# A change to a kernel

A Trainium2 kernel in raw Bass. Each change is traced through the code before it is run; then its result is given, and at the end why.

## The inputs

From the reference program:

~~~python
D_MODEL = 2048
BATCH = 1
SEQ = 256
DEPTH = 2
MIX_WIDTH = D_MODEL
HEAD_DIM = 128
ATTN_WIDTH = MIX_WIDTH // 2
N_HEADS = ATTN_WIDTH // HEAD_DIM
POOL_WIDTH = MIX_WIDTH - ATTN_WIDTH
POOL_WINDOWS = (2, 4, 8, 16)
N_POOL_GROUPS = len(POOL_WINDOWS)
POOL_GROUP = POOL_WIDTH // N_POOL_GROUPS
IN_WIDTH = 3 * ATTN_WIDTH + POOL_WIDTH
DILATED_CONFIGS = ((128, 1), (512, 4), (2048, 16))
Q_BLOCK = 64
ROPE_DIM = HEAD_DIM // 4
ROPE_THETA = 500000.0
D_FF = 4 * D_MODEL
EPS = 1e-6
NEG_BIG = -1e30
kernel_name = "hybrid_dilated_attn_multiscale_pool_encoder"
_drawn_inputs = setup_inputs
def setup_inputs(seed: int = 0) -> dict:
    key = jax.random.key(seed)
    ks = jax.random.split(key, 16)
    f32 = jnp.float32
    def gain(k, n):
        return 1.0 + 0.05 * jax.random.normal(k, (DEPTH, n), f32)
    x = jax.random.normal(ks[0], (BATCH, SEQ, D_MODEL), f32)
    positions = jnp.broadcast_to(jnp.arange(SEQ, dtype=jnp.int32), (BATCH, SEQ))
    return {
        "x": x,
        "positions": positions,
        "g_mix_pre": gain(ks[1], D_MODEL),
        "w_in": jax.random.normal(ks[2], (DEPTH, D_MODEL, IN_WIDTH), f32) * D_MODEL ** -0.5,
        "g_attn_out": gain(ks[3], ATTN_WIDTH),
        "w_pool": jax.random.normal(ks[4], (DEPTH, N_POOL_GROUPS, POOL_GROUP, POOL_GROUP), f32) * POOL_GROUP ** -0.5,
        "pool_scale": 1.0 + 0.1 * jax.random.normal(ks[5], (DEPTH, POOL_WIDTH), f32),
        "g_pool_out": gain(ks[6], POOL_WIDTH),
        "w_out": jax.random.normal(ks[7], (DEPTH, MIX_WIDTH, D_MODEL), f32) * MIX_WIDTH ** -0.5,
        "g_mix_post": gain(ks[8], D_MODEL),
        "g_ffn_pre": gain(ks[9], D_MODEL),
        "w_up": jax.random.normal(ks[10], (DEPTH, D_MODEL, D_FF), f32) * D_MODEL ** -0.5,
        "w_down": jax.random.normal(ks[11], (DEPTH, D_FF, D_MODEL), f32) * D_FF ** -0.5,
        "g_ffn_post": gain(ks[12], D_MODEL),
    }
def setup_inputs(seed=0):
    import zlib
    import numpy as np
    out = dict(_drawn_inputs(seed))
    spreads = {}
    factors = {}
    for name, (base, spread) in spreads.items():
        noise = np.random.default_rng([zlib.crc32(name.encode()), seed]).standard_normal(out[name].shape)
        drawn = base * np.exp(spread * noise) if base else spread * noise
        out[name] = __import__('jax').numpy.asarray(drawn.astype(out[name].dtype))
    for name, factor in factors.items():
        out[name] = (out[name] * factor).astype(out[name].dtype)
    return out
~~~

## The kernel

This version passes the check below. Parts that the changes do not touch are left out, as marked.

~~~python
import numpy as np
import concourse.bass as bass
from concourse import mybir
F32 = mybir.dt.float32
F32R = mybir.dt.float32r
I32 = mybir.dt.int32
ALU = mybir.AluOpType
ACT = mybir.ActivationFunctionType
AX = mybir.AxisListType
P = 128
D = 2048
SEQ = 256
DEPTH = 2
T = SEQ // P
HALF_W = D // 2
HEADS = HALF_W // 128
WINDOWS = (2, 4, 8, 16)
GROUP = HALF_W // len(WINDOWS)
D_FF = 4 * D
ROPE = 32
THETA = 500000.0
EPS = 1e-6
NEG_BIG = -1e30
CH = 512
KT = D // P
PAIRS = 4
FF_GROUPS = D_FF // D
UNITS_A = 8
CHUNKS = D // CH
HU_B1 = 2 * UNITS_A
HU_B2 = HU_B1 + CHUNKS
HU_F = HU_B2 + CHUNKS
HU_GROUP = 4 * CHUNKS
HU_LAYER = HU_F + FF_GROUPS * HU_GROUP
ACC_B1 = UNITS_A
ACC_B2 = ACC_B1 + CHUNKS
ACC_F = ACC_B2 + CHUNKS
ACC_LAYER = ACC_F + FF_GROUPS * 2 * CHUNKS
TB_Y = 4
TB_QK = 6
TB_H2 = 14
TB_F = 18
TB_LAYER = TB_F + FF_GROUPS * CHUNKS
XG_Y = 8
XG_O = 12
XG_H2 = 16
XG_LAYER = 24
SQ_Y = 8
SQ_B2 = 10
SQ_H2 = 18
SQ_F = 26
SQ_LAYER = 34
RS_X1, RS_P, RS_A, RS_POST1, RS_X2, RS_POST2 = 0, 2, 3, 4, 6, 8
RS_LAYER = 10
COL_X1, COL_P, COL_A, COL_POST1, COL_X2, COL_POST2 = 0, 2, 4, 6, 8, 10
G_MIX, G_FFN, G_ATTN, G_POOL, G_LAYER = 0, 16, 32, 40, 48
Y_ORDER = [(0, 0), (1, 0), (0, 1), (1, 1)]
def mix_order(t, c):
    return 4 * (c // 2) + 2 * t + c % 2
def ff_order(t, c):
    return 2 * c + t
BAND = P + max(WINDOWS) // 2
BAND_AT = SEQ - BAND
RING = 2 * PAIRS
RAW = PAIRS
XG_SLOTS = 2
T_INIT = 2 * CHUNKS
def trunc_bits(v, bits):
    m, e = np.frexp(v)
    return float(np.ldexp(np.trunc(np.ldexp(m, bits)), int(e) - bits))
def build(nc, x_in, positions, g_mix_pre, w_in, g_attn_out, w_pool, pool_scale, g_pool_out,
          w_out, g_mix_post, g_ffn_pre, w_up, w_down, g_ffn_post, out):
    top = [((nc.sbuf_base + 31) // 32) * 32]
    def region(nbytes):
        at = top[0]
        top[0] += (nbytes + 31) // 32 * 32
        assert top[0] <= nc.sbuf_usable_end, top[0]
        return at
    def at(name, shape, dtype, offset):
        return nc.alloc_sbuf_tensor_at(name, shape, dtype, offset=offset)
    def own(name, shape, dtype=F32):
        return at(name, shape, dtype, region(4 * int(np.prod(shape[1:]))))
    x = own("x", [P, T, D])
    raw = own("raw", [P, RAW, 2 * CH])
    w_hi = own("w_hi", [P, RING, 2 * CH], F32R)
    w_lo = own("w_lo", [P, RING, 2 * CH], F32R)
# ... lines 87 to 95 left out
    f_hi = at("f_hi", [P, KT, SEQ], F32R, r_f)
    f_lo = at("f_lo", [P, KT, SEQ], F32R, r_f + 4 * KT * SEQ)
# ... lines 98 to 110 left out
    act_f = at("act_f", [P, T, CH], F32, r_qkv)
    post_row = own("post_row", [P, D])
    r_xg = region(4 * XG_SLOTS * CH)
    xg = at("xg", [P, XG_SLOTS, CH], F32, r_xg)
    rope_tmp = at("rope_tmp", [P, 4, 4, 4, ROPE // 2], F32, r_xg)
    ident = own("ident", [P, P])
    bias = own("bias", [P, T, SEQ])
    band = own("band", [P, len(WINDOWS), T, BAND])
    rows_mix = at("rows_mix", [2 * KT, P], F32, r_f)
    rows_others = at("rows_others", [4 * KT, P], F32, r_f + 4 * P)
    gains_d = own("gains_d", [P, 2, DEPTH + 1, KT])
    gains_half = own("gains_half", [P, 2, DEPTH + 1, KT // 2])
    gain = own("gain", [P, G_LAYER])
    cos_t = own("cos_t", [P, T, ROPE // 2])
    sin_t = own("sin_t", [P, T, ROPE // 2])
    pos_i = own("pos_i", [P, T], I32)
    ss_x = own("ss_x", [P, T, CHUNKS])
    ss_post = own("ss_post", [P, T, CHUNKS])
    ss_p = own("ss_p", [P, T])
    mean_sq = own("mean_sq", [P, 12])
    rstd = own("rstd", [P, 12])
    neg_max = own("neg_max", [P, HEADS, T])
    den = own("den", [P, HEADS, T])
    rden = own("rden", [P, HEADS, T])
    minus_half = own("minus_half", [P, 2])
    ones = own("ones", [P, 1])
    warm = own("warm", [P, 1])
    rt = [own(f"rt{n}", [P, T, ROPE // 2]) for n in range(6)]
    rt_i = own("rt_i", [P, T, ROPE // 2], I32)
    pos_f = own("pos_f", [P, T])
    freq = own("freq", [P, ROPE // 2])
    acc_bank = [nc.alloc_psum_tensor(f"acc_bank{t}", [P, CH], F32) for t in range(T)]
    t_bank = [nc.alloc_psum_tensor(f"t_bank{n}", [P, CH], F32) for n in range(2)]
    s_bank = [nc.alloc_psum_tensor(f"s_bank{n}", [P, CH], F32) for n in range(2)]
    o_bank = nc.alloc_psum_tensor("o_bank", [P, CH], F32)
    ssa_bank = nc.alloc_psum_tensor("ssa_bank", [P, CH], F32)
    sem = nc.alloc_semaphore
    gains_loaded, others_loaded, pos_loaded = (sem("gains_loaded"), sem("others_loaded"),
                                               sem("pos_loaded"))
    ones_made, warm_done = sem("ones_made"), sem("warm_done")
    x_loaded = [sem(f"x_loaded{n}") for n in range(3)]
    raw_loaded = [sem(f"raw_loaded{p}") for p in range(RAW)]
    pool_w_loaded, scale_loaded = sem("pool_w_loaded"), sem("scale_loaded")
    post_row_loaded = sem("post_row_loaded")
    stored = sem("stored")
    hi_made, lo_made, w_used = sem("hi_made"), sem("lo_made"), sem("w_used")
    acc_done = sem("acc_done")
    acc_free = [sem(f"acc_free{t}") for t in range(T)]
# ... lines 159 to 162 left out
    sq_done, mean_ready, rstd_ready = sem("sq_done"), sem("mean_ready"), sem("rstd_ready")
    post_ready = sem("post_ready")
    f_ready, fhi_made, flo_made = sem("f_ready"), sem("fhi_made"), sem("flo_made")
    setup_done, gains_turned, gains_ready, gain_ready = (sem("setup_done"), sem("gains_turned"),
                                                         sem("gains_ready"), sem("gain_ready"))
    ident_made, table_step, band_ready, bias_ready = (sem("ident_made"), sem("table_step"),
                                                      sem("band_ready"), sem("bias_ready"))
    angle_ready, rope_table_ready = sem("angle_ready"), sem("rope_table_ready")
    pooled_done, pooled_ready, y_done, y_ready = (sem("pooled_done"), sem("pooled_ready"),
                                                  sem("y_done"), sem("y_ready"))
    rope_step = sem("rope_step")
    s_done, score_ready, max_ready = sem("s_done"), sem("score_ready"), sem("max_ready")
    exp_done, rden_ready, prob_ready = sem("exp_done"), sem("rden_ready"), sem("prob_ready")
    o_done, o_squared, o_summed = sem("o_done"), sem("o_squared"), sem("o_summed")
    ssa_done = sem("ssa_done")
    def h_cols(t):
        return slice(t * P, (t + 1) * P)
    def c_cols(c):
        return slice(c * CH, (c + 1) * CH)
    ld = bass.ds
    def f_out(dst, u, t):
        return dst[:, ld(u * 4, 4), h_cols(t)]
    def result_stands(eng, t, result, hu):
        if t == 0:
            eng.wait_ge(acc_done, result + 1)
        else:
            eng.wait_ge(w_used, RING + PAIRS * hu + PAIRS)
    with nc.Block() as block:
        @block.sync
        def _(sp):
            sp.dma_start(rows_mix[:, :], g_mix_pre.rearrange("l (k p) -> (l k) p", p=P)
                         ).then_inc(gains_loaded, 16)
            x_rows = x_in[0].rearrange("(t p) d -> t p d", p=P)
            sp.dma_start(x[:, 0, 0:D // 2], x_rows[0][:, 0:D // 2]).then_inc(x_loaded[0], 16)
            def load_half(w, l, row, col, hu):
                for p in range(PAIRS):
                    sp.wait_ge(lo_made, hu * PAIRS + p + 1)
                    src = w[ld(l, 1), ld(row + p * 2 * P, 2 * P), ld(col, CH)]
                    sp.dma_start(raw[:, p, :].rearrange("p (k c) -> p k c", k=2),
                                 src.rearrange("a (k p) c -> p (a k) c", p=P)
                                 ).then_inc(raw_loaded[p], 16)
            def load_unit(w, l, row, col, hu):
                load_half(w, l, row, col, hu)
                load_half(w, l, row + HALF_W, col, hu + 1)
            def load_post_row(g, l):
                src = g[ld(l, 1), :].to_broadcast([P, D])
                sp.dma_start(post_row[:, :], src).then_inc(post_row_loaded, 16)
            def load_group(l, g):
                hu = l * HU_LAYER + HU_F + g * HU_GROUP
                with sp.Fori(0, CHUNKS) as u:
                    load_unit(w_up, l, 0, g * D + u * CH, hu + u * 2)
                with sp.Fori(0, CHUNKS) as c:
                    load_unit(w_down, l, g * D, c * CH, hu + 2 * CHUNKS + c * 2)
            with sp.Fori(0, DEPTH) as l:
                hu = l * HU_LAYER
                with sp.Fori(0, 2) as u:
                    load_unit(w_in, l, 0, 3 * HALF_W + u * CH, hu + u * 2)
                sp.wait_ge(acc_done, l * ACC_LAYER + 1)
                sp.dma_start(w_pool_s[:, :, :],
                             w_pool[ld(l, 1)].rearrange("a g (c p) d -> p (a g c) d", p=P)
                             ).then_inc(pool_w_loaded, 16)
                sp.dma_start(scale_row[:, :], pool_scale[ld(l, 1), :].to_broadcast([P, HALF_W])
                             ).then_inc(scale_loaded, 16)
                with sp.Fori(0, 6) as u:
                    load_unit(w_in, l, 0, u * CH, hu + 4 + u * 2)
                sp.wait_ge(post_ready, T_INIT + l * 4 * CHUNKS)
                load_post_row(g_mix_post, l)
                with sp.Fori(0, CHUNKS) as c:
                    load_half(w_out, l, HALF_W, c * CH, hu + HU_B1 + c)
                with sp.Fori(0, CHUNKS) as c:
                    load_half(w_out, l, 0, c * CH, hu + HU_B2 + c)
                with sp.Fori(0, FF_GROUPS - 1) as g:
                    load_group(l, g)
                sp.wait_ge(post_ready, T_INIT + l * 4 * CHUNKS + 2 * CHUNKS)
                load_post_row(g_ffn_post, l)
                load_group(l, FF_GROUPS - 1)
            out_rows = out[0].rearrange("(t p) d -> t p d", p=P)
            for t in range(T):
                for c in range(CHUNKS):
                    sp.wait_ge(x_ready, 16 * DEPTH + t * CHUNKS + c + 1)
                    sp.dma_start(out_rows[t][:, c_cols(c)], x[:, t, c_cols(c)]).then_inc(stored, 16)
            sp.wait_ge(stored, 16 * T * CHUNKS)
        @block.tensor
        def _(pe):
            def pair(t, p, hu, half, hi, lo, k0, bank, first, last, result):
                slot = half * PAIRS + p
                begin, end = first and p == 0, last and p == PAIRS - 1
                if begin:
                    pe.wait_ge(acc_free[t], result + 1)
                if t == 0:
                    pe.wait_ge(lo_made, hu * PAIRS + p + 1 + RAW)
                for k in range(2):
                    kt = k0 + 2 * p + k
                    xh, xl = hi[:, kt, h_cols(t)], lo[:, kt, h_cols(t)]
                    wh = w_hi[:, slot, c_cols(k)]
                    wl = w_lo[:, slot, c_cols(k)]
                    pe.matmul(bank[:, :], xh, wh, start=begin and k == 0, stop=False)
                    pe.matmul(bank[:, :], xh, wl, start=False, stop=False)
                    mm = pe.matmul(bank[:, :], xl, wh, start=False, stop=end and k == 1)
                if t == 1:
                    mm.then_inc(w_used, 1)
                elif end:
                    mm.then_inc(acc_done, 1)
            def unit(hu, result, hi, lo, before=None):
                for n in range(4):
                    t, half = n // 2, n % 2
                    for p in range(PAIRS):
                        if before is not None:
                            before(n, p)
                        pair(t, p, hu + half, half, hi, lo, 8 * half, acc_bank[t],
                             half == 0, half == 1, result)
            def h_turns(l, h, which):
                for i in which:
                    t, c = i // CHUNKS, i % CHUNKS
                    pe.wait_ge(x_ready, l * 16 + 8 * h + i + 1)
                    if i >= 2:
                        pe.wait_ge(xg_ready, l * XG_LAYER + (0, XG_H2)[h] + i - 1)
                    for j in range(4):
                        tr = pe.transpose(t_bank[i % 2][:, h_cols(j)],
                                          x[:, t, c * CH + j * P:c * CH + (j + 1) * P],
                                          ident[:, :])
                    tr.then_inc(tb_done[i % 2], 1)
            def h_first_unit(l, h):
                def before(n, p):
                    if (n, p) == (1, 1):
                        h_turns(l, h, (4, 5))
                    if (n, p) == (2, 1):
                        h_turns(l, h, (6, 7))
                    if p % 2 == 0:
                        pe.wait_ge(st_lo, XG_SLOTS + l * XG_LAYER + (0, XG_H2)[h]
                                   + 2 * n + p // 2 + 1)
                return before
            pe.sem_inc(w_used, RING)
            for n in range(2):
                pe.sem_inc(acc_free[n], 1)
            pe.wait_ge(ident_made, 2)
            pe.wait_ge(gains_loaded, 16)
# ... lines 300 to 306 left out
            with pe.Fori(0, DEPTH) as l:
# ... lines 308 to 328 left out
                def pool_out(g):
                    pe.wait_ge(pooled_ready, l * 4 + g + 1)
                    if g < 2:
                        pe.wait_ge(pooled_ready, l * 4 + g + 3)
                    else:
                        pe.wait_ge(y_ready, l * 4 + g - 1)
                    for t in range(T):
                        for ct in range(2):
                            mm = pe.matmul(s_bank[g % 2][:, t * GROUP:(t + 1) * GROUP],
                                           pooled_t[:, 2 * g + ct, h_cols(t)],
                                           w_pool_s[:, 2 * g + ct, :], start=ct == 0, stop=ct == 1)
                    mm.then_inc(y_done, 1)
                def y_turn(i):
                    t, c = Y_ORDER[i]
                    pe.wait_ge(y_ready, l * 4 + 2 * c + 2)
                    if i >= 2:
                        pe.wait_ge(xg_ready, l * XG_LAYER + XG_Y + i - 1)
                    for j in range(4):
                        tr = pe.transpose(t_bank[i % 2][:, h_cols(j)],
                                          y[:, c, t, h_cols(j)], ident[:, :])
                    tr.then_inc(tb_done[i % 2], 1)
# ... lines 350 to 364 left out
                def scores(c):
                    for e in range(2):
                        pe.wait_ge(tb_free[e], l * 8 + 2 * c + 1)
                        if c == 0:
                            pe.wait_ge(y_ready, l * 4 + 3 + e)
                        else:
                            pe.wait_ge(score_ready, l * HEADS + 2 * c + e - 1)
                        for t in range(T):
                            mm = pe.matmul(s_bank[e][:, t * SEQ:(t + 1) * SEQ],
                                           qk_t[:, e, h_cols(t)], qk_t[:, e, SEQ:2 * SEQ],
                                           start=True, stop=True)
                        mm.then_inc(s_done, 1)
                def turn_probs(c):
                    for e in range(2):
                        pe.wait_ge(prob_ready, l * HEADS + 2 * c + e + 1)
                        pe.wait_ge(tb_free[e], l * 8 + 2 * c + 1)
                        for kt in range(T):
                            for t in range(T):
                                tr = pe.transpose(
                                    t_bank[e][:, kt * SEQ + t * P:kt * SEQ + (t + 1) * P],
                                    probs[:, e, t, h_cols(kt)], ident[:, :])
                        tr.then_inc(tb_done[e], 1)
# ... lines 387 to 418 left out
                def with_v1(n, p):
                    if (n, p) == (0, 2):
                        y_turn(0)
                        y_turn(1)
                    if (n, p) == (1, 2):
                        y_turn(2)
                        y_turn(3)
                    if (n, p) == (2, 2):
                        turn_qk(0)
                    if (n, p) == (3, 0):
                        scores(0)
# ... lines 430 to 469 left out
                def turn_f(g, u, t):
                    pe.wait_ge(f_ready, l * 32 + g * 8 + u * 2 + t + 1)
                    pe.wait_ge(flo_made, l * 32 + g * 8 + u * 2 + t + 1)
                    for j in range(4):
                        tr = pe.transpose(t_bank[t][:, h_cols(j)], act_f[:, t, h_cols(j)],
                                          ident[:, :])
                    tr.then_inc(tb_done[t], 1)
                def group(g, first, last):
                    hu = hu0 + HU_F + g * HU_GROUP
                    r = a0 + ACC_F + g * (2 * CHUNKS)
                    h_before = h_first_unit(l, 1) if first else None
                    def up_first(n, p):
                        if h_before is not None:
                            h_before(n, p)
                        if (n, p) == (3, 2):
                            turn_f(g, 0, 0)
                    unit(hu, r, h_hi, h_lo, up_first)
                    with pe.Fori(1, CHUNKS) as u:
                        def up_next(n, p):
                            if (n, p) == (1, 2):
                                turn_f(g, u - 1, 1)
                            if (n, p) == (3, 2):
                                turn_f(g, u, 0)
                        unit(hu + u * 2, r + u, h_hi, h_lo, up_next)
                    def down_first(n, p):
                        if (n, p) == (1, 2):
                            turn_f(g, CHUNKS - 1, 1)
                        if p == 0:
                            pe.wait_ge(flo_made, T + l * 32 + g * 8 + (3, 7, 4, 8)[n])
                    def down_last(n, p):
                        if (n, p) in ((2, 3), (3, 1)):
                            with pe.If(l < DEPTH - 1):
                                h_turns(l + 1, 0, (0, 1) if n == 2 else (2, 3))
                    unit(hu + 2 * CHUNKS, r + CHUNKS, f_hi, f_lo, down_first)
                    with pe.Fori(1, CHUNKS - 1 if last else CHUNKS) as c:
                        unit(hu + 2 * CHUNKS + c * 2, r + CHUNKS + c, f_hi, f_lo)
                    if last:
                        unit(hu + HU_GROUP - 2, r + 2 * CHUNKS - 1, f_hi, f_lo, down_last)
                group(0, True, False)
                with pe.Fori(1, FF_GROUPS - 1) as g:
                    group(g, False, False)
                group(FF_GROUPS - 1, False, True)
        @block.scalar
        def _(act):
            def split_hi(hu, half, which=range(PAIRS)):
                for p in which:
                    act.wait_ge(raw_loaded[p], hu * 16 + 16)
                    act.wait_ge(w_used, hu * PAIRS + p + 1)
                    act.copy(w_hi[:, half * PAIRS + p, :], raw[:, p, :]).then_inc(hi_made, 1)
            def stationary_hi(i, dst, slot, k):
                act.wait_ge(xg_ready, i + 1)
                act.copy(dst, xg[:, slot, :].rearrange("p (k n) -> p k n", k=k)).then_inc(st_hi, 1)
            def h_chunks(l, h, which):
                for i in which:
                    t, c = i // CHUNKS, i % CHUNKS
                    stationary_hi(l * XG_LAYER + (0, XG_H2)[h] + i,
                                  h_hi[:, 4 * c:4 * c + 4, h_cols(t)], i % 2, 4)
            def h_squares(l, h, t):
                for c in range(CHUNKS):
                    i = t * CHUNKS + c
                    act.wait_ge(x_ready, l * 16 + 8 * h + i + 1)
                    if h or i:
                        act.wait_ge(sq_done, l * SQ_LAYER + (0, SQ_H2)[h] + i)
                    act.activation(junk[:, :], x[:, t, c_cols(c)], ACT.Square,
                                   accum_out=ss_x[:, t, c:c + 1]).then_inc(sq_done, 1)
            def h_first_unit(l, h, hu):
                split_hi(hu + 1, 1, (1, 2, 3))
                h_squares(l, h, 0)
                h_chunks(l, h, range(4, 8))
                h_squares(l, h, 1)
            def take_proj(l, u, t):
                act.wait_ge(rstd_ready, T + l * RS_LAYER + RS_X1 + t + 1)
                result_stands(act, t, l * ACC_LAYER + u, l * HU_LAYER + u * 2 + 1)
                act.mul(proj_out(u, t), acc_bank[t][:, :], rstd[:, COL_X1 + t:COL_X1 + t + 1]
                        ).then_inc(acc_free[t], 1)
            def proj_out(u, t):
                if isinstance(u, int):
                    return proj[:, u, t, :]
                return proj[:, ld(u, 1), t, :].rearrange("p a c -> p (a c)")
            act.wait_ge(ones_made, 1)
            act.copy(warm[:, :], ones[:, :]).then_inc(warm_done, 1)
            x_rows = x_in[0].rearrange("(t p) d -> t p d", p=P)
            act.wait_ge(x_loaded[0], 16)
            row = 0
            for g in (g_ffn_pre, g_attn_out, g_pool_out):
                n = DEPTH * g.shape[1] // P
# ... lines 556 to 568 left out
            with act.Fori(0, DEPTH) as l:
# ... lines 570 to 588 left out
                def take_pooled(g):
                    act.wait_ge(pooled_done, l * 4 + g + 1)
                    act.copy(pooled_t[:, 2 * g:2 * g + 2, :],
                             s_bank[g % 2][:, :].rearrange("p (c n) -> p c n", c=2)
                             ).then_inc(pooled_ready, 1)
# ... lines 594 to 608 left out
                def take_qk(c):
                    for e in range(2):
                        act.wait_ge(tb_done[e], l * TB_LAYER + TB_QK + 2 * c + 1)
                        act.copy(qk_t[:, e, :], t_bank[e][:, :]).then_inc(tb_free[e], 1)
                def exponentials(c):
                    for e in range(2):
                        h = 2 * c + e
                        act.wait_ge(max_ready, l * HEADS + h + 1)
                        for t in range(T):
                            ex = act.activation(probs[:, e, t, :], probs[:, e, t, :], ACT.Exp,
                                                bias=neg_max[:, h, t:t + 1],
                                                accum_out=den[:, h, t:t + 1])
                            ex.then_inc(exp_done, 1)
# ... lines 622 to 627 left out
                def take_probs_t(c):
                    for e in range(2):
                        act.wait_ge(tb_done[e], l * TB_LAYER + TB_QK + 2 * c + 2)
                        act.copy(probs_t[:, e, :, :],
                                 t_bank[e][:, :].rearrange("p (k n) -> p k n", k=2)
                                 ).then_inc(tb_free[e], 1)
                def take_mix(t, c):
                    act.wait_ge(rstd_ready, T + l * RS_LAYER + RS_P + 1)
                    result_stands(act, t, a0 + ACC_B1 + c, hu0 + HU_B1 + c)
                    act.mul(acc[:, t, c_cols(c)], acc_bank[t][:, :],
                            rstd[:, COL_P + t:COL_P + t + 1]).then_inc(acc_free[t], 1)
# ... lines 639 to 657 left out
                def post_square(base, n, result, t, c):
                    act.wait_ge(acc_free[t], 1 + result + 1)
                    act.wait_ge(sq_done, l * SQ_LAYER + base + n)
                    act.activation(junk[:, :], acc[:, t, ld(c * CH, CH)], ACT.Square,
                                   accum_out=ss_post[:, t, ld(c, 1)]).then_inc(sq_done, 1)
                def mix_square(t, c):
                    post_square(SQ_B2, mix_order(t, c), a0 + ACC_B2 + c, t, c)
# ... lines 665 to 676 left out
                h_chunks(l, 1, (2, 3))
                split_hi(hu_f + 1, 1, (0,))
                mix_square(1, 3)
                def activate(g, u, t):
                    act.wait_ge(rstd_ready, T + l * RS_LAYER + RS_X2 + t + 1)
                    result_stands(act, t, a0 + ACC_F + g * 8 + u,
                                  hu0 + HU_F + g * HU_GROUP + u * 2 + 1)
                    act.activation(act_f[:, t, :], acc_bank[t][:, :], ACT.Relu,
                                   scale=rstd[:, COL_X2 + t:COL_X2 + t + 1]
                                   ).then_inc(acc_free[t], 1)
                    act.wait_ge(acc_free[t], 1 + a0 + ACC_F + g * 8 + u + 1)
                    act.activation(act_f[:, t, :], act_f[:, t, :], ACT.Square
                                   ).then_inc(f_ready, 1)
                def f_chunk_hi(g, u, t):
                    act.wait_ge(tb_done[t], l * TB_LAYER + TB_F + g * 4 + u + 1)
                    act.copy(f_out(f_hi, u, t), t_bank[t][:, :].rearrange("p (k n) -> p k n", k=4)
                             ).then_inc(fhi_made, 1)
                def up_unit(g, u, hu):
                    activate(g, u, 0)
                    split_hi(hu + 2, 0)
                    f_chunk_hi(g, u, 0)
                    split_hi(hu + 3, 1, (0, 1, 2))
                    activate(g, u, 1)
                    split_hi(hu + 3, 1, (3,))
                    f_chunk_hi(g, u, 1)
                def group(g, first, last):
                    hu = hu0 + HU_F + g * HU_GROUP
                    if first:
                        h_first_unit(l, 1, hu)
                    with act.Fori(0, CHUNKS) as u:
                        up_unit(g, u, hu + u * 2)
                    if not last:
                        with act.Fori(0, CHUNKS) as c:
                            split_hi(hu + 8 + c * 2 + 2, 0)
                            split_hi(hu + 8 + c * 2 + 3, 1)
                        return
                    r = a0 + ACC_F + g * 8 + CHUNKS
                    with act.Fori(0, CHUNKS - 1) as c:
                        post_square(SQ_F, c * 2, r + c, 0, c)
                        split_hi(hu + 8 + c * 2 + 2, 0)
                        split_hi(hu + 8 + c * 2 + 3, 1)
                        post_square(SQ_F, c * 2 + 1, r + c, 1, c)
                    c = CHUNKS - 1
                    post_square(SQ_F, 2 * c, r + c, 0, c)
                    with act.If(l < DEPTH - 1):
                        split_hi(hu + HU_GROUP, 0)
                        h_chunks(l + 1, 0, (0, 1))
                        h_chunks(l + 1, 0, (2, 3))
                        split_hi(hu + HU_GROUP + 1, 1, (0,))
                    post_square(SQ_F, 2 * c + 1, r + c, 1, c)
                    act.wait_ge(sq_done, (l + 1) * SQ_LAYER)
                group(0, True, False)
                with act.Fori(1, FF_GROUPS - 1) as g:
                    group(g, False, False)
                group(FF_GROUPS - 1, False, True)
        @block.vector
        def _(dve):
            def split_lo(hu, half, which=range(PAIRS)):
                for p in which:
                    dve.wait_ge(hi_made, hu * PAIRS + p + 1)
                    slot = half * PAIRS + p
                    dve.tensor_tensor(w_lo[:, slot, :], raw[:, p, :],
                                      w_hi[:, slot, :].bitcast(F32), ALU.subtract
                                      ).then_inc(lo_made, 1)
            def scaled(i, slot, bank, g, k):
                dve.wait_ge(st_lo, i + 1)
                dve.tensor_tensor(
                    xg[:, slot, :].rearrange("p (k n) -> p k n", k=k),
                    bank[:, :].rearrange("p (k n) -> p k n", k=k),
                    gain[:, g:g + k, None].to_broadcast([P, k, CH // k]), ALU.mult
                    ).then_inc(xg_ready, 1)
            def mean(col, src):
                dve.tensor_scalar(src, src, 1.0 / D, EPS, ALU.mult, ALU.add,
                                  accum_out=mean_sq[:, col:col + 1]).then_inc(mean_ready, 1)
            def add_posts(l, h, which):
                for i in which:
                    t, c = i // CHUNKS, i % CHUNKS
                    col = (COL_POST2, COL_POST1)[h] + t
                    dve.wait_ge(rstd_ready, l * RS_LAYER + h * (RS_POST1 + T) + t + 1)
                    dve.wait_ge(post_ready, l * 4 * CHUNKS + h * (2 * CHUNKS)
                                + (ff_order, mix_order)[h](t, c) + 1)
                    dve.scalar_tensor_tensor(x[:, t, c_cols(c)], acc[:, t, c_cols(c)],
                                             rstd[:, col:col + 1], x[:, t, c_cols(c)],
                                             ALU.mult, ALU.add).then_inc(x_ready, 1)
            def h_chunks(l, h, which):
                for i in which:
                    dve.wait_ge(tb_done[i % 2], l * TB_LAYER + (0, TB_H2)[h] + i // 2 + 1)
                    scaled(l * XG_LAYER + (0, XG_H2)[h] + i, i % 2, t_bank[i % 2],
                           (G_MIX, G_FFN)[h] + 4 * (i % CHUNKS), 4)
            def mean_x(l, h, t):
                dve.wait_ge(sq_done, l * SQ_LAYER + (0, SQ_H2)[h] + 4 + 4 * t)
                mean((COL_X1, COL_X2)[h] + t, ss_x[:, t, :])
            def h_first_unit(l, h, hu):
                add_posts(l, h, (4, 5))
                split_lo(hu + 1, 1, (2, 3))
                mean_x(l, h, 0)
                h_chunks(l, h, (4, 5))
                add_posts(l, h, (6, 7))
                h_chunks(l, h, (6, 7))
            dve.sem_inc(lo_made, RAW)
            dve.sem_inc(flo_made, T)
            dve.memset(ones[:, :], 1.0).then_inc(ones_made, 1)
            dve.memset(rstd[:, :], 1.0).then_inc(setup_done, 1)
            dve.memset(acc[:, 1, :], 0.0).then_inc(setup_done, 1)
# ... lines 781 to 804 left out
            for n in range(2):
                src = s_bank[1][:, (2 + n) * KT:(3 + n) * KT]
                dve.tensor_copy(gains_half[:, n, 0:DEPTH, :],
                                src.rearrange("p (l k) -> p l k", l=DEPTH)).then_inc(gains_ready, 1)
            split_lo(1, 1, (0, 1))
            dve.wait_ge(gain_ready, 4)
# ... lines 811 to 813 left out
            with dve.Fori(0, DEPTH) as l:
# ... lines 815 to 844 left out
                def scale_pooled(g):
                    dve.wait_ge(y_done, l * 4 + g + 1)
                    row = scale_row[:, g * GROUP:(g + 1) * GROUP]
                    dve.tensor_tensor(y[:, g // 2, :, (g % 2) * GROUP:(g % 2 + 1) * GROUP],
                                      s_bank[g % 2][:, :].rearrange("p (t n) -> p t n", t=T),
                                      row[:, None, :].to_broadcast([P, T, GROUP]), ALU.mult
                                      ).then_inc(y_ready, 1)
# ... lines 852 to 866 left out
                dve.tensor_scalar(mean_sq[:, COL_P:COL_P + 2], ss_p[:, :], 1.0 / HALF_W, EPS,
                                  ALU.mult, ALU.add).then_inc(mean_ready, 1)
                def masked_scores(c):
                    for e in range(2):
# ... lines 871 to 874 left out
                        dve.scalar_tensor_tensor(
                            probs[:, e].rearrange("p t n -> p (t n)"), s_bank[e][:, :],
                            float(P) ** -0.5, bias[:, :, :].rearrange("p t n -> p (t n)"),
                            ALU.mult, ALU.add).then_inc(score_ready, 1)
                        dve.wait_ge(score_ready, l * HEADS + h + 1)
                        dve.tensor_reduce(neg_max[:, h, :], probs[:, e, :, :], AX.X, ALU.max,
                                          negate=True).then_inc(max_ready, 1)
                def normalised(c):
                    for e in range(2):
                        h = 2 * c + e
                        dve.wait_ge(exp_done, l * 2 * HEADS + 2 * h + 2)
                        dve.reciprocal(rden[:, h, :], den[:, h, :]).then_inc(rden_ready, 1)
                        dve.wait_ge(rden_ready, l * HEADS + h + 1)
                        dve.tensor_scalar(probs[:, e, 0, :], probs[:, e, 0, :], rden[:, h, 0:1],
                                          None, ALU.mult)
                        dve.tensor_scalar(probs[:, e, 1, :], probs[:, e, 1, :], rden[:, h, 1:2],
                                          None, ALU.mult).then_inc(prob_ready, 1)
                split_lo(hu0 + 16, 0)
                dve.wait_ge(bias_ready, 1)
# ... lines 894 to 913 left out
                def mixed(t, c):
                    result_stands(dve, t, a0 + ACC_B2 + c, hu0 + HU_B2 + c)
                    dve.scalar_tensor_tensor(acc[:, t, c_cols(c)],
                                             (acc_bank, s_bank)[c % 2][t][:, :],
                                             rstd[:, COL_A + t:COL_A + t + 1],
                                             acc[:, t, c_cols(c)], ALU.mult, ALU.add
                                             ).then_inc(acc_free[t], 1)
                def mean_post(base, n, col, t):
                    dve.wait_ge(sq_done, l * SQ_LAYER + base + n + 1)
                    mean(col + t, ss_post[:, t, :])
                dve.wait_ge(ssa_done, l + 1)
                dve.tensor_scalar(mean_sq[:, COL_A:COL_A + 2], ssa_bank[:, 0:2],
                                  1.0 / HALF_W, EPS, ALU.mult, ALU.add).then_inc(mean_ready, 1)
                dve.wait_ge(rstd_ready, T + l * RS_LAYER + RS_A + 1)
                mixed(0, 0)
# ... lines 929 to 947 left out
                def f_chunk_lo(g, u, t):
                    dve.wait_ge(fhi_made, l * 32 + g * 8 + u * 2 + t + 1)
                    dve.tensor_tensor(f_out(f_lo, u, t),
                                      t_bank[t][:, :].rearrange("p (k n) -> p k n", k=4),
                                      f_out(f_hi, u, t).bitcast(F32), ALU.subtract
                                      ).then_inc(flo_made, 1)
                def down_sum(g, c, t, first):
                    result_stands(dve, t, a0 + ACC_F + g * 8 + CHUNKS + c,
                                  hu0 + HU_F + g * HU_GROUP + 2 * CHUNKS + c * 2 + 1)
                    dst = acc[:, t, ld(c * CH, CH)]
                    if first:
                        dve.tensor_copy(dst, acc_bank[t][:, :]).then_inc(acc_free[t], 1)
                    else:
                        dve.tensor_tensor(dst, acc_bank[t][:, :], dst, ALU.add
                                          ).then_inc(acc_free[t], 1)
                def group(g, first, last):
                    hu = hu0 + HU_F + g * HU_GROUP
                    def up_unit(u, at_start):
                        split_lo(hu + u * 2 + 2, 0)
                        if at_start:
                            mean_x(l, 1, 1)
                        f_chunk_lo(g, u, 0)
                        split_lo(hu + u * 2 + 3, 1)
                        f_chunk_lo(g, u, 1)
                    if first:
                        h_first_unit(l, 1, hu)
                        up_unit(0, True)
                    with dve.Fori(1 if first else 0, CHUNKS) as u:
                        up_unit(u, False)
                    with dve.Fori(0, CHUNKS - 1 if last else CHUNKS) as c:
                        down_sum(g, c, 0, first)
                        split_lo(hu + 8 + c * 2 + 2, 0)
                        split_lo(hu + 8 + c * 2 + 3, 1)
                        down_sum(g, c, 1, first)
                    if not last:
                        return
                    c = CHUNKS - 1
                    for src, at_col in ((gains_d, G_MIX), (gains_half, G_ATTN)):
                        n = 2 * src.shape[3]
                        dve.tensor_copy(gain[:, at_col:at_col + n],
                                        src[:, :, ld(l + 1, 1), :].rearrange("p y a k -> p (y a) k")
                                        ).then_inc(gain_ready, 1)
                    down_sum(g, c, 0, first)
                    mean_post(SQ_F, ff_order(0, c), COL_POST2, 0)
                    add_posts(l + 1, 0, range(4))
                    with dve.If(l < DEPTH - 1):
                        dve.wait_ge(gain_ready, 4 + 2 * l + 2)
                        h_chunks(l + 1, 0, (0, 1))
                        split_lo(hu + HU_GROUP, 0, (0, 1, 2))
                        h_chunks(l + 1, 0, (2, 3))
                        split_lo(hu + HU_GROUP, 0, (3,))
                    down_sum(g, c, 1, first)
                    with dve.If(l < DEPTH - 1):
                        split_lo(hu + HU_GROUP + 1, 1, (0,))
                    mean_post(SQ_F, ff_order(1, c), COL_POST2, 1)
                    with dve.If(l < DEPTH - 1):
                        split_lo(hu + HU_GROUP + 1, 1, (1,))
                group(0, True, False)
                with dve.Fori(1, FF_GROUPS - 1) as g:
                    group(g, False, False)
                group(FF_GROUPS - 1, False, True)
            add_posts(DEPTH, 0, range(4, 8))
        @block.gpsimd
        def _(pool):
            def stationary_lo(i, hi, lo, slot, k):
                pool.wait_ge(st_hi, i + 1)
                pool.tensor_tensor(lo, xg[:, slot, :].rearrange("p (k n) -> p k n", k=k),
                                   hi.bitcast(F32), ALU.subtract).then_inc(st_lo, 1)
            def h_chunks(l, h, which):
                for i in which:
                    t, c = i // CHUNKS, i % CHUNKS
                    stationary_lo(l * XG_LAYER + (0, XG_H2)[h] + i,
                                  h_hi[:, 4 * c:4 * c + 4, h_cols(t)],
                                  h_lo[:, 4 * c:4 * c + 4, h_cols(t)], i % 2, 4)
            def h_first_unit(l, h):
                root(l, (RS_X1, RS_X2)[h], (COL_X1, COL_X2)[h])
                h_chunks(l, h, range(4, 8))
                root(l, (RS_X1, RS_X2)[h] + 1, (COL_X1, COL_X2)[h] + 1)
            def root(l, rs, col, n=1):
                pool.wait_ge(mean_ready, l * RS_LAYER + rs + 1)
                pool.tensor_tensor(rstd[:, col:col + n], mean_sq[:, col:col + n],
                                   minus_half[:, 0:n], ALU.pow).then_inc(rstd_ready, 1)
            def post_gain(l, h, t, c):
                pool.wait_ge(sq_done, l * SQ_LAYER + (SQ_F, SQ_B2)[h]
                             + (ff_order, mix_order)[h](t, c) + 1)
                part = acc[:, t, c_cols(c)]
                pool.tensor_tensor(part, part, post_row[:, c_cols(c)], ALU.mult
                                   ).then_inc(post_ready, 1)
            pool.sem_inc(st_lo, XG_SLOTS)
            pool.sem_inc(rstd_ready, T)
            pool.sem_inc(post_ready, T_INIT)
            pool.memset(ident[:, :], 0.0).then_inc(ident_made, 1)
            pool.memset(minus_half[:, :], -0.5).then_inc(table_step, 1)
            pool.wait_ge(ident_made, 1)
            pool.affine_select(ident[:, :], ident[:, :], [[-1, P]], ALU.not_equal, 1.0, base=0,
                               channel_multiplier=1).then_inc(ident_made, 1)
            pool.wait_ge(table_step, 1)
            steps = [1]
            def step(ins):
                steps[0] += 1
                ins.then_inc(table_step, 1)
                pool.wait_ge(table_step, steps[0])
            def rope_tables():
                ang, theta_c, r, turns, p1, p2 = (a[:, :, :] for a in rt)
                q = rt_i[:, :, :]
                half = ROPE // 2
                inv = THETA ** (-np.arange(0, ROPE, 2, dtype=np.float64) / ROPE)
                inv = inv.astype(np.float32)
                for n in range(half):
                    step(pool.memset(freq[:, n:n + 1], float(inv[n])))
                pool.wait_ge(pos_loaded, 16)
                step(pool.tensor_copy(pos_f[:, :], pos_i[:, :]))
                for t in range(T):
                    step(pool.tensor_scalar(rt[2][:, t, :], freq[:, :], pos_f[:, t:t + 1], None,
                                            ALU.mult))
                step(pool.memset(turns, 0.0))
                for unit in (2.0 ** 20, 2.0 ** 9):
                    step(pool.tensor_scalar(q, r, 1.0 / unit, None, ALU.mult))
                    step(pool.tensor_copy(p1, q))
# ... lines 1067 to 1121 left out
            def band_table():
# ... lines 1123 to 1127 left out
                for n, w in enumerate(WINDOWS):
# ... lines 1129 to 1134 left out
                    for jt in range(T):
# ... lines 1136 to 1142 left out
                        step(pool.tensor_tensor(b, b, eye[:, jt, :], ALU.subtract))
                pool.sem_inc(band_ready, 1)
            h_chunks(0, 0, range(4))
            with pool.Fori(0, DEPTH) as l:
                xg0 = l * XG_LAYER
                h_first_unit(l, 0)
                with pool.If(l < 1):
                    rope_tables()
                    bias_table()
                    band_table()
                for i in range(4):
                    t, c = Y_ORDER[i]
                    stationary_lo(xg0 + XG_Y + i, f_hi[:, 8 + 4 * c:12 + 4 * c, h_cols(t)],
                                  f_lo[:, 8 + 4 * c:12 + 4 * c, h_cols(t)], i % 2, 4)
                root(l, RS_P, COL_P, 2)
                for c in range(CHUNKS):
                    stationary_lo(xg0 + XG_O + c, f_hi[:, 2 * c:2 * c + 2, :],
                                  f_lo[:, 2 * c:2 * c + 2, :], c % 2, 2)
                root(l, RS_A, COL_A, 2)
                pool.wait_ge(post_row_loaded, l * 32 + 16)
                for t, c in ((0, 0), (0, 1), (1, 0), (1, 1), (0, 2)):
                    post_gain(l, 1, t, c)
                root(l, RS_POST1, COL_POST1)
                post_gain(l, 1, 0, 3)
                h_chunks(l, 1, range(4))
                post_gain(l, 1, 1, 2)
                root(l, RS_POST1 + 1, COL_POST1 + 1)
                post_gain(l, 1, 1, 3)
                h_first_unit(l, 1)
                pool.wait_ge(post_row_loaded, l * 32 + 32)
                for c in range(CHUNKS - 1):
                    for t in range(T):
                        post_gain(l, 0, t, c)
                root(l, RS_POST2, COL_POST2)
                post_gain(l, 0, 0, CHUNKS - 1)
                with pool.If(l < DEPTH - 1):
                    h_chunks(l + 1, 0, range(4))
                root(l, RS_POST2 + 1, COL_POST2 + 1)
                post_gain(l, 0, 1, CHUNKS - 1)
_INS = ("x", "positions", "g_mix_pre", "w_in", "g_attn_out", "w_pool", "pool_scale", "g_pool_out",
        "w_out", "g_mix_post", "g_ffn_pre", "w_up", "w_down", "g_ffn_post")
def kernel(**inputs):
    import concourse.bacc as bacc
    from concourse.bass_utils import run_bass_kernel_spmd
    nc = bacc.Bacc("TRN2", target_bir_lowering=False, num_devices=1, dynamic_dma_scratch_size=1024)
    arrays, args = {}, []
    for name in _INS:
        a = np.ascontiguousarray(inputs[name])
        arrays[f"in_{name}"] = a
        args.append(nc.dram_tensor(f"in_{name}", a.shape, mybir.dt.from_np(a.dtype),
                                   kind="ExternalInput").ap())
    out = nc.dram_tensor("out", (1, SEQ, D), F32, kind="ExternalOutput").ap()
    build(nc, *args, out)
    r = run_bass_kernel_spmd(nc, [arrays], core_ids=[0])
    return r.results[0]["out"]
~~~

## The check

Each version is built for the chip and then run in the instruction-level simulator with its race detector on. The run must end, and the outputs must be finite and agree with the reference within bounds. A version can fail by a data race, a semaphore race, a deadlock, NaN or inf, wrong values, a read of memory that it has not written, or a refusal by the build. The simulator fills memory that was never written with NaN and refuses most reads of bytes that still belong to an earlier tile. The race detector takes semaphore waits and drains, with what follows from them, as order. Queue order serves between TensorE's matmuls and transposes, except in the row-tile case below; on another engine it does not order a compute instruction's write after an earlier compute instruction's read, whatever the distance. It also counts as data races, when nothing orders them, two engines on one PSUM bank and 32-partition quadrant, reads included; two matmuls from different row tiles of one tiling mode into one bank and quadrant; and two Pool instructions in which different Q7 cores both read or both write the same 16 partitions, the cores being counted from each operand's start partition. A wait on an engine's compute instruction covers its earlier compute instructions. Most reads of SBUF or PSUM bytes last written under another tensor's name are refused, padding included.

## Change 1, to the kernel above

~~~diff
--- before.py
+++ after.py
@@ -175,6 +175,8 @@
     exp_done, rden_ready, prob_ready = sem("exp_done"), sem("rden_ready"), sem("prob_ready")
     o_done, o_squared, o_summed = sem("o_done"), sem("o_squared"), sem("o_summed")
     ssa_done = sem("ssa_done")
+    neg_made = sem("neg_made")
+    lo_landed = [sem(f"lo_landed{n}") for n in range(4)]
     def h_cols(t):
         return slice(t * P, (t + 1) * P)
     def c_cols(c):
@@ -187,6 +189,8 @@
             eng.wait_ge(acc_done, result + 1)
         else:
             eng.wait_ge(w_used, RING + PAIRS * hu + PAIRS)
+    def summed_unit(l, g, c):
+        return (l * (FF_GROUPS - 2) + g - 1) * (CHUNKS - 1) + c - 1
     with nc.Block() as block:
         @block.sync
         def _(sp):
@@ -263,6 +267,11 @@
                     mm.then_inc(w_used, 1)
                 elif end:
                     mm.then_inc(acc_done, 1)
+            def lo_by_dma(l, g, c):
+                def before(n, p):
+                    if n < 2 and p % 2:
+                        pe.wait_ge(lo_landed[2 * n + p // 2], 16 * summed_unit(l, g, c) + 16)
+                return before
             def unit(hu, result, hi, lo, before=None):
                 for n in range(4):
                     t, half = n // 2, n % 2
@@ -502,7 +511,8 @@
                                 h_turns(l + 1, 0, (0, 1) if n == 2 else (2, 3))
                     unit(hu + 2 * CHUNKS, r + CHUNKS, f_hi, f_lo, down_first)
                     with pe.Fori(1, CHUNKS - 1 if last else CHUNKS) as c:
-                        unit(hu + 2 * CHUNKS + c * 2, r + CHUNKS + c, f_hi, f_lo)
+                        unit(hu + 2 * CHUNKS + c * 2, r + CHUNKS + c, f_hi, f_lo,
+                             None if first or last else lo_by_dma(l, g, c))
                     if last:
                         unit(hu + HU_GROUP - 2, r + 2 * CHUNKS - 1, f_hi, f_lo, down_last)
                 group(0, True, False)
@@ -516,6 +526,12 @@
                     act.wait_ge(raw_loaded[p], hu * 16 + 16)
                     act.wait_ge(w_used, hu * PAIRS + p + 1)
                     act.copy(w_hi[:, half * PAIRS + p, :], raw[:, p, :]).then_inc(hi_made, 1)
+            def split_hi_neg(hu, half):
+                for p in range(PAIRS):
+                    split_hi(hu, half, (p,))
+                    if p % 2:
+                        act.mul(w_lo[:, half * PAIRS + p, :], raw[:, p, :], -1.0
+                                ).then_inc(neg_made, 1)
             def stationary_hi(i, dst, slot, k):
                 act.wait_ge(xg_ready, i + 1)
                 act.copy(dst, xg[:, slot, :].rearrange("p (k n) -> p k n", k=k)).then_inc(st_hi, 1)
@@ -706,9 +722,12 @@
                     with act.Fori(0, CHUNKS) as u:
                         up_unit(g, u, hu + u * 2)
                     if not last:
-                        with act.Fori(0, CHUNKS) as c:
-                            split_hi(hu + 8 + c * 2 + 2, 0)
-                            split_hi(hu + 8 + c * 2 + 3, 1)
+                        split = split_hi if first else split_hi_neg
+                        with act.Fori(0, CHUNKS - 1) as c:
+                            split(hu + 8 + c * 2 + 2, 0)
+                            split(hu + 8 + c * 2 + 3, 1)
+                        split_hi(hu + HU_GROUP, 0)
+                        split_hi(hu + HU_GROUP + 1, 1)
                         return
                     r = a0 + ACC_F + g * 8 + CHUNKS
                     with act.Fori(0, CHUNKS - 1) as c:
@@ -738,6 +757,13 @@
                     dve.tensor_tensor(w_lo[:, slot, :], raw[:, p, :],
                                       w_hi[:, slot, :].bitcast(F32), ALU.subtract
                                       ).then_inc(lo_made, 1)
+            def split_lo_even(l, g, c, hu, half):
+                for p in range(PAIRS):
+                    if p % 2 == 0:
+                        split_lo(hu, half, (p,))
+                    else:
+                        dve.wait_ge(neg_made, 4 * summed_unit(l, g, c) + 2 * half + p // 2 + 1)
+                        dve.sem_inc(lo_made, 1)
             def scaled(i, slot, bank, g, k):
                 dve.wait_ge(st_lo, i + 1)
                 dve.tensor_tensor(
@@ -974,12 +1000,20 @@
                         up_unit(0, True)
                     with dve.Fori(1 if first else 0, CHUNKS) as u:
                         up_unit(u, False)
-                    with dve.Fori(0, CHUNKS - 1 if last else CHUNKS) as c:
+                    with dve.Fori(0, CHUNKS - 1) as c:
                         down_sum(g, c, 0, first)
-                        split_lo(hu + 8 + c * 2 + 2, 0)
-                        split_lo(hu + 8 + c * 2 + 3, 1)
+                        if first or last:
+                            split_lo(hu + 8 + c * 2 + 2, 0)
+                            split_lo(hu + 8 + c * 2 + 3, 1)
+                        else:
+                            split_lo_even(l, g, c + 1, hu + 8 + c * 2 + 2, 0)
+                            split_lo_even(l, g, c + 1, hu + 8 + c * 2 + 3, 1)
                         down_sum(g, c, 1, first)
                     if not last:
+                        down_sum(g, CHUNKS - 1, 0, first)
+                        split_lo(hu + HU_GROUP, 0)
+                        split_lo(hu + HU_GROUP + 1, 1)
+                        down_sum(g, CHUNKS - 1, 1, first)
                         return
                     c = CHUNKS - 1
                     for src, at_col in ((gains_d, G_MIX), (gains_half, G_ATTN)):
@@ -1169,6 +1203,18 @@
                 root(l, RS_POST1 + 1, COL_POST1 + 1)
                 post_gain(l, 1, 1, 3)
                 h_first_unit(l, 1)
+                with pool.Fori(1, FF_GROUPS - 1) as g:
+                    with pool.Fori(1, CHUNKS) as c:
+                        for half in range(2):
+                            for p in (1, 3):
+                                k = 2 * half + p // 2
+                                pool.wait_ge(neg_made, 4 * summed_unit(l, g, c) + k + 1)
+                                src = w_down[ld(l, 1), ld(g * D + half * HALF_W + p * 2 * P, 2 * P),
+                                             ld(c * CH, CH)]
+                                pool.dma_start(
+                                    w_lo[:, half * PAIRS + p, :].rearrange("p (k c) -> p k c", k=2),
+                                    src.rearrange("a (k p) c -> p (a k) c", p=P),
+                                    accum_op=ALU.add).then_inc(lo_landed[k], 16)
                 pool.wait_ge(post_row_loaded, l * 32 + 32)
                 for c in range(CHUNKS - 1):
                     for t in range(T):
~~~

### Trace

1. Hunks in order.
- New semaphores `neg_made` and `lo_landed[0..3]`.
- `summed_unit(l, g, c)` numbers the down units c = 1..3 of groups g = 1, 2.
- PE `lo_by_dma` waits on `lo_landed[2n + p//2]` for n < 2 and odd p.
- PE `group` passes that hook to the down units of the middle groups.
- ACT `split_hi_neg` adds `act.mul(w_lo[...], raw[:, p, :], -1.0)` for odd p and increments `neg_made`.
- ACT `group` shortens the loop to 3 trips and peels the last split as plain `split_hi`.
- DVE `split_lo_even` keeps `split_lo` for even p. For odd p it waits on `neg_made`, then runs `dve.sem_inc(lo_made, 1)`.
- DVE `group` gets the same peeling.
- Pool gains a loop of accumulating DMAs from `w_down` into the odd `w_lo` slots, each incrementing `lo_landed[k]` by 16.

2. Counts. HU_B1 = 16, HU_B2 = 20, HU_F = 24, HU_GROUP = 16, HU_LAYER = 88. For l = 0, g = 1, hu = 40, and down unit c uses half-units 48 + 2c and 49 + 2c. ACT trip c = 0 splits 50 and 51, which is unit c = 1, and DVE passes `c + 1` accordingly. `summed_unit` gives 0 at (0,1,1), 2 at (0,1,3), 3 at (0,2,1), 5 at (0,2,3), 6 at (1,1,1) and 11 at (1,2,3). Each unit adds 4 to `neg_made`, in the order (half 0, p 1), (0, 3), (1, 1), (1, 3), which is k = 0..3. Waits run 1..4 for the first unit and 45..48 for the last, and ACT makes 12 × 4 = 48 increments. Each `lo_landed[k]` gains 16 per unit, and PE waits 16 up to 192. The counts agree.

3. Peeling. The old trip c = 3 split `hu + 8 + 6 + 2` = hu + 16 and hu + 17, equal to `hu + HU_GROUP` and the next one. DVE keeps its sequence of `down_sum`, two splits, `down_sum`. For the last group the bound was already `CHUNKS - 1`. `lo_made` still gains 4 per half-unit, so no later wait value shifts.

4. Can `act.mul` overwrite a `w_lo` slot that PE still reads? The preceding `split_hi` holds `act.wait_ge(w_used, hu * PAIRS + p + 1)`, which is 202 for (50, 1). With the initial RING = 8 this is increment 194, the t = 1 pair (48, 1) on the same slot 1. That wait precedes the mul on ACT. The earlier writer of the slot, DVE or the previous DMA, was waited on by PE before that pair. The copy beside the mul writes `w_hi` and only shares a read of `raw`. Closed by the `w_used` wait.

5. The accumulating DMA. It reads and writes the slot after `pool.wait_ge(neg_made, 4 * summed_unit(l, g, c) + k + 1)`, so the negated values stand under the name `w_lo`. PE reads the slot at t = 0 after the `lo_landed` wait, and the t = 1 matmuls follow in TensorE order. The source rows `g * D + half * HALF_W + p * 2 * P` and columns `c * CH` match `load_half` for `w_down`. Can two DMAs share `lo_landed[k]` in flight? The next one needs the next mul on that slot, which needs `w_used` from the pair that waited for this DMA, so only one is ever outstanding.

6. Legality and value. The Trainium skill, "DMA: Bandwidth & Descriptors", gives both accumulate and cast to the GpSimd queue and says a float32r destination always casts; the DMA is issued from `pool`. Whether cast and accumulate combine, and whether `dynamic_dma_scratch_size=1024` holds 128 × 2 runs of 2 KiB, the Trainium skill does not say. The intended value is −round(raw) + raw, the same residual that `split_lo` forms. This stays an open but unproven risk at build time.

7. Deadlock? Pool enters the loop after `h_first_unit(l, 1)`, whose results serve group 0. Its next duties are `post_gain` calls for the last group, which starts after all muls of g = 2. The mul for (50, 1) needs `raw_loaded[1]`, loaded after `lo_made` ≥ 202, and `w_used` ≥ 202; both come from half-units 48 and 49. No cycle forms.

8. Is `raw[:, 1, :]` reloaded too soon? SP loads (51, 1) after `sp.wait_ge(lo_made, hu * PAIRS + p + 1)` = 206. After (49, 3) the count is 4 + 50 × 4 = 204. Reaching 206 takes two increments. The p = 2 `tensor_tensor` is issued only after the p = 1 `sem_inc`, so 206 always includes that `sem_inc`. It followed `neg_made` ≥ 1, which covers the mul and the earlier copy on ACT. The odd slot is safe.

9. The even slot. DVE's stream for half-unit 50 reads: wait `hi_made` ≥ 201; `tensor_tensor(w_lo[:, 0, :], raw[:, 0, :], ...)` with `.then_inc(lo_made, 1)`; wait `neg_made` ≥ 1; `dve.sem_inc(lo_made, 1)`. Two waits use the value 205. PE pair (50, 0) waits `hu * PAIRS + p + 1 + RAW` = 205 before reading `w_lo` slot 0. SP waits 51 × 4 + 0 + 1 = 205 before overwriting `raw[:, 0, :]`. Which increment brings the count from 204 to 205?

10. The Trainium skill, "PSUM — Partial Sum Buffer", classes semaphore operations as sequencer-only instructions and warns that the sequencer waits only for earlier instructions to be dispatched, not completed. So the `sem_inc` can fire while the p = 0 `tensor_tensor` still runs, unless its wait implies that completion. `neg_made` ≥ 1 follows ACT's copies for p = 0 and 1 and the mul, which rest on `lo_made` ≤ 202 and `w_used` ≤ 202 (step 7). None of them depends on the p = 0 subtract of half-unit 50. No `dve.wait_ge(lo_made, 205)` and no drain stands between the two lines. The two increments are unordered, and either one meets the waits for 205.

11. Consequence. If the `sem_inc` supplies 205, PE reads `w_lo` slot 0 while DVE writes it, and SP's DMA overwrites `raw[:, 0, :]` while DVE reads it. The same shape repeats at 207, between the p = 2 subtract and the p = 3 `sem_inc`, then at 209 and 211 for half-unit 51, and in all 12 units. The subtract will usually finish first in time, since ACT has a copy and a mul to do, but nothing in the semaphores enforces that.

12. The left-out parts (tables, `masked_scores`, `mix_values`, `pooled`, `turn_qk`, `with_v0`) are untouched by the diff and decide nothing here.

13. Weighing. Steps 2 to 5, 7 and 8 close on quoted waits. Step 6 leaves a possible build refusal that no printed line establishes. Steps 9 to 11 show an ordering gap present on every schedule, first met at l = 0, g = 1, half-unit 50, on `lo_made` at 205. The ambiguous wait comes before the accesses to `w_lo` and `raw` that it fails to protect, so it ranks above the resulting data race. The forecast is a semaphore race on `lo_made`.

Verdict before the run: it fails with a semaphore race (chance of passing: 17 in 100).

### Result

The version failed with a semaphore race.

~~~text
SemaphoreRace: DVE (I-7650) increments semaphore 117:lo_made from 205 to 206 and is not ordered after SP (I-8774)'s wait for it >= 205, which can be met by DVE (I-7632) (incremented it to 205) and also by this update: on hardware the wait may pass after either.
~~~

## Trying a fix

Step 10 found it: DVE I-7632, the p = 0 subtract, takes `lo_made` to 205, and I-7650, the `sem_inc`, takes it to 206 unordered, so SP's wait for 205 is ambiguous. The `sem_inc` needs a wait for the preceding subtract's count; every odd p passes this line.

~~~diff
--- before.py
+++ after.py
@@ -764,4 +764,5 @@
                     else:
                         dve.wait_ge(neg_made, 4 * summed_unit(l, g, c) + 2 * half + p // 2 + 1)
+                        dve.wait_ge(lo_made, hu * PAIRS + p + RAW)
                         dve.sem_inc(lo_made, 1)
             def scaled(i, slot, bank, g, k):
~~~

For half-unit 50 the new wait asks 205 at p = 1 and 207 at p = 3, exactly what the preceding subtract supplies, so each `sem_inc` follows the counted increment. DVE waits only on issued work, so no cycle forms, and later counts stay. The remaining risk is the accumulating DMA into the float32r `w_lo`, whose rounding or access checks the first fault may have hidden; the waits around it appear complete. Chance of passing: 85 in 100.

The patched version passed the check.

The pass confirms the repair and settles the forecast's doubt: the accumulating DMA into `w_lo` built and its values agreed within bounds; the patched version was not run on a chip. The patch cures the fault and keeps the whole change. It gives up some overlap: DVE holds the `sem_inc`, and what follows it, until the preceding even subtract has completed. One line in `split_lo_even` serves both halves and all 12 units.

## Why change 1 failed

The deciding rule is in the Trainium skill, "PSUM — Partial Sum Buffer": a sequencer-only increment waits for dispatch of earlier instructions, not their completion. A chip could therefore be harmed: SP could overwrite `raw[:, 0, :]`, or PE read `w_lo` slot 0, during the subtract (not run). Before the change each of these increments of `lo_made` was the completion of a DVE subtract, so they came in order. The opening `dve.sem_inc(lo_made, RAW)` precedes every `split_lo`.

The trace in hindsight. Steps 9 and 10 hold and decided it: they named `lo_made`, the value 205, SP's wait and the two unordered DVE increments. The first result settles the build doubt of step 6, since the kernel built and ran up to the race; the patched version's pass settles its doubt about cast with accumulate in the simulator, because the outputs agreed within bounds. Step 11's "will usually finish first in time" was a timing guess; the message shows that order for this run only.

To carry over. When a change swaps an engine instruction's `.then_inc` for a bare `sem_inc` on a counting semaphore, check whether an earlier engine increment of that semaphore can still be in flight, and which waits sit on the value in between. An increment that such a wait does not count is safe when it is ordered after the wait, or after the increments that the wait counts; the patch uses the second.
